# A change to a kernel

A Trainium2 kernel in Tile. Each change is traced through the code before it is run; then its result is given, and at the end why.

## The inputs

From the reference program:

~~~python
D_MODEL = 4096
BATCH = 1
SEQ = 256
DEPTH = 1
PLE_DIM = 256
EPS = 1e-6
NEG_INF = -1e30
MLA_HEADS = 16
Q_LORA = 1024
KV_LORA = 512
QK_NOPE = 128
QK_ROPE = 64
V_HEAD = 128
MLA_WIDTH = MLA_HEADS * V_HEAD
ROPE_THETA = 10000.0
Q_BLOCK = 128
DIL_HEADS = 16
DIL_HEAD_DIM = 128
DIL_WIDTH = DIL_HEADS * DIL_HEAD_DIM
DIL_PATTERNS = ((128, 1), (512, 4), (2048, 16))
ALIBI_MAX_BIAS = 8.0
MIX_WIDTH = MLA_WIDTH + DIL_WIDTH
IN_SPLITS = (Q_LORA, KV_LORA, QK_ROPE, MLA_WIDTH, DIL_WIDTH, DIL_WIDTH, DIL_WIDTH, DIL_WIDTH)
IN_WIDTH = sum(IN_SPLITS)
kernel_name = 'hybrid_mla_dilated_encoder_layer'
_drawn_inputs = setup_inputs
def setup_inputs(seed: int = 0) -> dict:
    key = jax.random.key(seed)
    ks = jax.random.split(key, 16)
    def dense(k, shape):
        return jax.random.normal(k, shape, jnp.float32) * shape[-2] ** -0.5
    def gain(k, shape):
        return 1.0 + 0.1 * jax.random.normal(k, shape, jnp.float32)
    return {
        'x': jax.random.normal(ks[0], (BATCH, SEQ, D_MODEL), jnp.float32),
        'p': jax.random.normal(ks[1], (DEPTH, BATCH, SEQ, PLE_DIM), jnp.float32),
        'positions': jnp.broadcast_to(jnp.arange(SEQ, dtype=jnp.int32)[None, :], (BATCH, SEQ)),
        'g_mix': gain(ks[2], (DEPTH, D_MODEL)),
        'w_in': dense(ks[3], (DEPTH, D_MODEL, IN_WIDTH)),
        'g_q_latent': gain(ks[4], (DEPTH, Q_LORA)),
        'w_uq': dense(ks[5], (DEPTH, Q_LORA, MLA_HEADS * (QK_NOPE + QK_ROPE))),
        'g_kv_latent': gain(ks[6], (DEPTH, KV_LORA)),
        'w_ukv': dense(ks[7], (DEPTH, KV_LORA, MLA_HEADS * (QK_NOPE + V_HEAD))),
        'g_out_mla': gain(ks[8], (DEPTH, MLA_WIDTH)),
        'g_out_dil': gain(ks[9], (DEPTH, DIL_WIDTH)),
        'w_out': dense(ks[10], (DEPTH, MIX_WIDTH, D_MODEL)),
        'w_ple': dense(ks[11], (DEPTH, PLE_DIM, D_MODEL)),
        'g_ple': gain(ks[12], (DEPTH, D_MODEL)),
        'w_ple_gate': dense(ks[13], (DEPTH, D_MODEL, D_MODEL)),
        'g_final': gain(ks[14], (D_MODEL,)),
    }
def setup_inputs(seed=0):
    import zlib
    import numpy as np
    out = dict(_drawn_inputs(seed))
    spreads = {}
    factors = {'g_ple': 3.513}
    for name, (base, spread) in spreads.items():
        noise = np.random.default_rng([zlib.crc32(name.encode()), seed]).standard_normal(out[name].shape)
        drawn = base * np.exp(spread * noise) if base else spread * noise
        out[name] = jnp.asarray(drawn.astype(out[name].dtype))
    for name, factor in factors.items():
        out[name] = (out[name] * factor).astype(out[name].dtype)
    return out
~~~

## The kernel

This version passes the check below. Parts that the changes do not touch are left out, as marked.

~~~python
import math
from contextlib import ExitStack
import numpy as np
import concourse.bass as bass
import concourse.tile as tile
from concourse import mybir
from concourse.masks import make_identity
from concourse._compat import with_exitstack
F32 = mybir.dt.float32
F32R = mybir.dt.float32r
I32 = mybir.dt.int32
AF = mybir.ActivationFunctionType
ALU = mybir.AluOpType
AX = mybir.AxisListType
P = 128
S = 256
NT = S // P
DM = 4096
HEADS = 16
Q_LORA, KV_LORA, NOPE, ROPE, HD = 1024, 512, 128, 64, 128
WIDTH = HEADS * HD
# ... lines 22 to 25 left out
OFF_GA = Q_LORA + KV_LORA + ROPE
OFF_Q, OFF_K, OFF_V, OFF_GB = (OFF_GA + i * WIDTH for i in range(1, 5))
# ... lines 28 to 31 left out
    half = ROPE // 2
# ... lines 33 to 36 left out
    both = np.stack([dist, n]).reshape(2, NT, P, S).transpose(2, 0, 1, 3)
# ... lines 38 to 45 left out
    for _ in range(n):
# ... lines 47 to 52 left out
class Chunk:
    def __init__(self, src, nk, n, lhs, banks, done, needs=lambda j: (), per=2, ts=(0, 1), keep=None):
        self.src, self.nk, self.n, self.lhs, self.banks = src, nk, n, lhs, banks
        self.done, self.needs, self.per, self.ts, self.keep = done, needs, per, ts, keep
        self.ps = None
@with_exitstack
def encoder_layer(ctx: ExitStack, tc: tile.TileContext, x, p, positions, g_mix, w_in, g_q_latent, w_uq,
# ... lines 60 to 63 left out
    w_in, w_uq, w_ukv, w_out, w_ple, w_ple_gate = (w[0] for w in (w_in, w_uq, w_ukv, w_out, w_ple, w_ple_gate))
    cp = ctx.enter_context(tc.tile_pool(name="cp", bufs=1))
    wp = ctx.enter_context(tc.tile_pool(name="wp", bufs=3))
    sp = ctx.enter_context(tc.tile_pool(name="sp", bufs=1))
    pp = ctx.enter_context(tc.tile_pool(name="pp", bufs=1, space=bass.MemoryType.PSUM))
    ctx.enter_context(tc.manual_schedule())
    names = {}
    def slot(tag, shape, dtype=F32):
        names[tag] = names.get(tag, 0) + 1
        return sp.tile([P, *shape], dtype, tag=tag, name=f"{tag}_{names[tag]}")
    def bank(tag, shape, bufs=1):
        names[tag] = names.get(tag, 0) + 1
        return pp.tile([P, *shape], F32, tag=tag, name=f"{tag}_{names[tag]}", bufs=bufs)
    turns = ["t0", "t1"]
    def turn_bank(shape):
        turns.append(turns.pop(0))
        return bank(turns[-1], shape)
    def plain(t):
        return t.bitcast(F32)
    def split(hi, lo, src, scale=None):
        if scale is None:
            nc.scalar.activation(hi, src, AF.Copy)
            nc.vector.tensor_tensor(lo, src, plain(hi), op=ALU.subtract)
        else:
            nc.scalar.activation(hi, src, AF.Copy, scale=scale)
            nc.vector.scalar_tensor_tensor(lo, src, scale, plain(hi), op0=ALU.mult, op1=ALU.subtract)
    def split_rows(hi, lo, src, scale):
        n = src.shape[1]
        for k in range(n):
            nc.scalar.activation(hi[:, k], src[:, k], AF.Copy, scale=scale[:, k:k + 1])
        for k in range(n):
            nc.vector.scalar_tensor_tensor(lo[:, k], src[:, k], scale[:, k:k + 1], plain(hi[:, k]), op0=ALU.mult,
                                           op1=ALU.subtract)
    def mm(ps, a, b, start, stop):
        (ah, al), (bh, bl) = a, b
        nc.tensor.matmul(ps, ah, bh, start=start, stop=False)
        nc.tensor.matmul(ps, ah, bl, start=False, stop=False)
        nc.tensor.matmul(ps, al, bh, start=False, stop=stop)
    ident = cp.tile([P, P], F32, name="ident")
# ... lines 103 to 105 left out
    st = cp.tile([P, 128], F32, name="st")
    taken = [0]
    def stat(n):
        lo = taken[0]
        taken[0] += n
        assert taken[0] <= 128
        return st[:, lo:lo + n]
# ... lines 113 to 116 left out
    G, at = {"mix": gT[:, :32]}, 0
    for key, g, n in rows:
        nc.gpsimd.dma_start(gains[at:at + n, 1, :], g[0].rearrange("(k p) -> k p", p=P))
        G[key] = gT[:, 32 + at:32 + at + n]
# ... lines 121 to 127 left out
    def turn_gains(i, at, n):
        tp = turn_bank([2 * S])
# ... lines 130 to 134 left out
    def rotary_tables():
        half = ROPE // 2
# ... lines 137 to 162 left out
    def rotate(dst, src, tmp, h):
        half = ROPE // 2
        for t in range(NT):
            c = cc[:, t].unsqueeze(1).to_broadcast([P, h, ROPE])
            s1 = ss[:, t, :half].unsqueeze(1).to_broadcast([P, h, half])
            s2 = ss[:, t, half:].unsqueeze(1).to_broadcast([P, h, half])
            nc.gpsimd.tensor_tensor(dst[:, t], src[:, t], c, op=ALU.mult)
            nc.gpsimd.tensor_tensor(tmp[:, t, :, :half], src[:, t, :, half:], s1, op=ALU.mult)
            nc.gpsimd.tensor_tensor(tmp[:, t, :, half:], src[:, t, :, :half], s2, op=ALU.mult)
        nc.gpsimd.tensor_tensor(dst, dst, tmp, op=ALU.add)
    rs_a, rs_b = stat(NT), stat(NT)
    def rsqrt_mean(dst, total, n):
        w = dst.shape[1]
        a, t = rs_a[:, :w], rs_b[:, :w]
        nc.vector.tensor_scalar(a, total, 1.0 / n, EPS, op0=ALU.mult, op1=ALU.add)
        bits = dst.bitcast(I32)
        nc.vector.tensor_scalar(bits, a.bitcast(I32), 1, None, op0=ALU.logical_shift_right)
        nc.vector.tensor_scalar(bits, bits, -1.0, float(0x5F3759DF), op0=ALU.mult, op1=ALU.add)
        for _ in range(3):
            yield
            nc.vector.scalar_tensor_tensor(t, dst, -0.5, dst, op0=ALU.mult, op1=ALU.mult)
            nc.vector.tensor_tensor(t, t, a, op=ALU.mult)
            nc.vector.scalar_tensor_tensor(dst, t, 1.5, dst, op0=ALU.add, op1=ALU.mult)
    flags, urgent, waiting, running = set(), [], [], []
    ticks = [0, -9]
    def spawn(task):
        urgent.append(task)
    def advance():
        ticks[0] += 1
        if waiting and len(running) < 5 and ticks[0] - ticks[1] >= 2 and waiting[0][0] <= flags:
            running.append(waiting.pop(0)[1])
            ticks[1] = ticks[0]
        for pool in (urgent, running):
# ... lines 196 to 202 stand in the diff
    xjunk = slot("T4", [2, 512])
    def load_x(i):
        xs[i] = slot(f"T{i % 4}", [NT, 512])
        for o in (0, 256) if i == 0 else (0,):
            n = 256 if i == 0 else 512
            nc.sync.dma_start(xs[i][:, :, o:o + n],
                              x[:, 512 * i + o:512 * i + o + n].rearrange("(t p) k -> p t k", p=P))
            yield
    def x_turn(b, tps):
        for k in range(2):
            for t in range(NT):
                c = (2 * (b % 2) + k) * P
                nc.tensor.transpose(tps[k][:, t * P:(t + 1) * P], xs[b // 2][:, t, c:c + P], ident)
    def x_square(b):
        i, o = divmod(b, 2)
        if o:
            nc.scalar.activation(xjunk[:, 0], xs[i][:, o], AF.Square, accum_out=sq[:, o, i:i + 1])
        else:
            nc.vector.scalar_tensor_tensor(xjunk[:, 1], xs[i][:, o], 1.0, xs[i][:, o], op0=ALU.mult, op1=ALU.mult,
                                           accum_out=sq[:, o, i:i + 1])
    def x_bank(b):
# ... lines 224 to 230 stand in the diff
        tot = stat(NT)
        nc.vector.tensor_reduce(tot, sq, axis=AX.X, op=ALU.add)
        yield from rsqrt_mean(rx, tot, DM)
# ... lines 234 to 240 stand in the diff
    T7 = {}
    sums = stat(NT * 6).rearrange("p (c t) -> p c t", t=NT)
    def turn_c(bs):
        for b in bs:
            tp = turn_bank([2, S])
            for k in range(2):
                for t in range(NT):
                    nc.tensor.transpose(tp[:, k, t * P:(t + 1) * P], c_tok[t][:, (2 * b + k) * P:(2 * b + k + 1) * P],
                                        ident)
            yield
            key, o = ("q", 2 * b) if b < 4 else ("kv", 2 * b - 8)
            split_rows(*(q[:, o:o + 2] for q in cT[key]), tp, G[key][:, o:o + 2])
            yield
    def done_a(i):
        def task(ps):
            if i == 0:
                yield from x_stats()
                for t in range(NT):
                    c_tok.append(slot(f"B{t}", [OFF_GA]))
                qh, ql = slot("B4", [8, S], F32R), slot("B5", [8, S], F32R)
                kv = slot("B6", [2, 4, S], F32R)
                cT["q"], cT["kv"] = (qh, ql), (kv[:, 0], kv[:, 1])
            for t in range(NT):
                dst = c_tok[t][:, 400 * i:400 * (i + 1)]
                if t:
                    nc.vector.tensor_scalar(dst, ps[t], rx[:, t:t + 1], None, op0=ALU.mult)
                else:
                    nc.scalar.activation(dst, ps[t], AF.Copy, scale=rx[:, t:t + 1])
            yield
            if i == 3:
                spawn(latents())
# ... lines 272 to 274 left out
            for lo, hi in zip(ends, ends[1:]):
                c = 4 if lo == Q_LORA else 5 if lo > Q_LORA else i
                for t in range(NT):
                    nc.scalar.activation(junk[:, :hi - lo], c_tok[t][:, lo:hi], AF.Square,
                                         accum_out=sums[:, c, t:t + 1])
# ... lines 280 to 284 left out
            if i == 3:
                tot = stat(2 * NT).rearrange("p (a t) -> p a t", a=2)
# ... lines 287 to 294 left out
    def latents():
# ... lines 296 to 303 left out
        for _ in range(3):
            yield
        tp = turn_bank([2, S])
# ... lines 307 to 314 left out
    def attend(h, q_src, k_src, pe, v, y, dil):
        tp = turn_bank([4, P])
# ... lines 317 to 326 left out
        for t in range(NT):
# ... lines 328 to 330 left out
            if pe is not None:
                both = pe[0]()[:, t * P:(t + 1) * P]
# ... lines 333 to 361 left out
        tp = turn_bank([NT, S])
# ... lines 363 to 383 left out
        def task(ps):
            q = slot("T5", [NT, 2, NOPE + ROPE])
            kq = slot("T6", [1024])
            pairs[i] = {"q": q, "kq": kq}
            for t in range(NT):
                nc.scalar.activation(q[:, t].rearrange("p h c -> p (h c)"), ps[t], AF.Copy, scale=rqs[:, t:t + 1])
            both = kq[:, 512:].rearrange("p (t h d r) -> p t h d r", t=NT, h=2, d=2)
            rotate(both[:, :, :, 0], q[:, :, :, NOPE:], both[:, :, :, 1], 2)
            yield
            yield
            nc.scalar.activation(both[:, :, :, 1], both[:, :, :, 0], AF.Copy)
            yield
            tp = turn_bank([2, S])
            for h in range(2):
                for t in range(NT):
                    nc.tensor.transpose(tp[:, h, t * P:(t + 1) * P], both[:, t, h].rearrange("p d r -> p (d r)"),
                                        ident)
            yield
            pe = slot("Q0", [2, S], F32R)
            nc.scalar.activation(pe, tp, AF.Copy)
            nc.vector.tensor_tensor(pe[ROPE:], tp[ROPE:], plain(pe[ROPE:]), op=ALU.subtract)
            pairs[i]["pe"] = pe
            flags.add(("uq", i))
        return task
    def done_uk(i):
        def task(ps):
# ... lines 410 to 422 left out
            for hh in range(2):
                h = 2 * i + hh
                waiting.append(({("uq", i)}, attend(
# ... lines 426 to 429 left out
                    lambda kt, hh=hh: tuple(v[:, j, kt, hh] for j in range(2)),
# ... lines 431 to 435 left out
    us, yT = {}, {}
    ry = {0: stat(NT), 1: stat(NT)}
    def y_stats(dil):
# ... lines 439 to 441 left out
        tp = turn_bank([2 * S])
# ... lines 443 to 448 left out
    def done_gate(dil, c):
        def task(ps):
# ... lines 451 to 465 left out
            for b in range(2):
                w = u[:, :, S * b:S * (b + 1)]
                tp = turn_bank([2, S])
# ... lines 469 to 472 left out
                for k in range(2):
                    kt = 2 * b + k
# ... lines 475 to 481 left out
            else:
                both = slot(f"B{4 * dil + c}", [2, 4, S], F32R)
# ... lines 484 to 490 left out
    class Two:
        def __init__(self, tiles):
            self.tiles = tiles
# ... lines 494 to 496 left out
    def done_d(i, g):
        def task(ps):
            if i == 0:
                grp["qk"] = slot("B5", [2, NT, 512])
            if i == 0 and g == 0:
                E["d"] = slot("T7", [2, NT, S])
                nc.gpsimd.dma_start(E["d"], c_dist)
            if i < 2:
                for t in range(NT):
                    sc = (rx if i else rxq)[:, t:t + 1]
                    dst = grp["qk"][:, i, t]
                    if t:
                        nc.vector.tensor_scalar(dst, ps[t], sc, None, op0=ALU.mult)
                    else:
                        nc.scalar.activation(dst, ps[t], AF.Copy, scale=sc)
                yield
                return
            if g in (0, 2):
                yb[g // 2] = slot("B6", [8, S]) if g == 0 else Two([slot(b, [4, S]) for b in ("B7a", "B7b")])
            v = slot("B4", [2, NT, 512], F32R)
            for t in range(NT):
                split(v[:, 0, t], v[:, 1, t], ps[t], rx[:, t:t + 1])
            qk = grp["qk"]
            for hh in range(4):
                h = 4 * g + hh
                cols = slice(hh * HD, (hh + 1) * HD)
                waiting.append((set(), attend(
                    h,
                    lambda t, cols=cols: qk[:, 0, t, cols],
                    lambda t, cols=cols: qk[:, 1, t, cols],
                    None,
                    lambda kt, cols=cols: tuple(v[:, j, kt, cols] for j in range(2)),
                    y_rows(yb, h), True)))
            yield
# ... lines 531 to 537 stand in the diff
    def need_y(j):
        return [("yT", kt // 16, (kt // 4) % 4) for kt in (2 * j, 2 * j + 1)]
# ... lines 540 to 578 stand in the diff
                    self.left[m] = self.left.get(m, 0) + (1 if kind == "fast" else 2)
        def product(self, m, a, b):
            first = m not in self.ps
            if first:
                self.ps[m] = bank(self.TAGS[m], [Q])
            self.left[m] -= 1
            mm(self.ps[m], a, b, first, self.left[m] == 0)
        def load(self, kt):
            r = wp.tile([P, 2, Q], F32, tag="raw", name=f"raw_{kt}", bufs=RAW)
            nc.sync.dma_start(r.rearrange("p a b -> p (a b)"), self.w[kt * P:(kt + 1) * P, :])
            return r
        def plain_step(self, kt):
            box = []
            def run(hi, lo):
                a = [tuple(q[:, t * P:(t + 1) * P] for q in self.lhs(kt)) for t in range(NT)]
                for m, t, h in (("M2", 0, 0), ("X", 1, 1), ("M3", 0, 1), ("M4", 1, 0)):
                    self.product(m, a[t], (hi[:, h], lo[:, h]))
            def both(hi, lo):
                split(hi, lo, box[0])
            return [Step(lambda: box.append(self.load(kt)), both, run, self.needs(kt), 1)]
        def fast_steps(self, j):
            r, T = [], []
            (A11, A21), (A12, A22) = [[lambda k=k, t=t: tuple(q[:, t * P:(t + 1) * P] for q in self.lhs(k))
                                       for t in range(NT)] for k in (2 * j, 2 * j + 1)]
            S = lambda n: (lambda: self.sums[j][n])
# ... lines 604 to 610 stand in the diff
                split(hi[:, 0], lo[:, 0], r[0][:, 0])
            def split2(hi, lo):
                t = T[0]
                nc.scalar.activation(hi, r[1], AF.Copy)
                sub(t[:, 2], r[1][:, 1], t[:, 0])
                sub(t[:, 3], r[1][:, 0], t[:, 2])
                nc.vector.tensor_tensor(lo, r[1], plain(hi), op=ALU.subtract)
            def run(*which):
                def go(hi, lo):
# ... lines 620 to 641 stand in the diff
                two(ALU.subtract, u[:, 2], a[:, 1], a[:, 0])
                two(ALU.subtract, u[:, 3], a[:, 2], u[:, 1])
                yield
# ... lines 645 to 653 stand in the diff
    FAST, WIDE = 6, 3
    zs = {}
    def z_dst(j):
        if j == 0:
            whole = slot("B0", [2, 2 * Q], F32R)
            pT.append(whole[:, 0].rearrange("p (a k t) -> p a k t", a=2, k=2))
            zs[0] = whole[:, 1].rearrange("p (a i c) -> p a i c", a=2, i=4)
        elif j in (1, 3):
            both = slot(f"B{2 + j // 2}", [2, 2, 4, P], F32R)
            zs[j], zs[j + 1] = both[:, 0], both[:, 1]
        elif j == 5:
            zs[5] = slot("B7a", [2, 4, P], F32R)
            rest = slot("B7b", [2, Q])
# ... lines 667 to 679 stand in the diff
    P4 = {}
    WIDE_PLE = {(0, 0): "m0", (0, 1): "s", (1, 0): "o", (1, 1): "t0"}
    def wide_ple(k):
        ps = {}
        def step(kt):
            box = []
            def load():
                box.append(wp.tile([P, 2, Q], F32, tag="raw", name=f"raw_e{kt}", bufs=RAW))
                nc.sync.dma_start(box[0].rearrange("p a b -> p (a b)"),
                                  w_ple[kt * P:(kt + 1) * P, 1024 * k:1024 * (k + 1)])
            def run(hi, lo):
                for (t, h), tag in WIDE_PLE.items():
                    if kt == 0:
                        ps[t, h] = bank(tag, [Q])
                    mm(ps[t, h], tuple(pT[0][:, i, kt, t * P:(t + 1) * P] for i in range(2)), (hi[:, h], lo[:, h]),
                       kt == 0, kt == 1)
                if kt:
                    spawn(out())
            return Step(load, lambda hi, lo: split(hi, lo, box[0]), run, ["pT", ("mid", k)], 1)
        def out():
            for at in WIDE_PLE:
                nc.scalar.activation(P4[at], ps[at], AF.Copy)
                if at[1]:
                    yield
        return [step(0), step(1)]
    def wide_mid(k, blk):
        def task():
            e = blk.e = slot("B1", [4, Q])
            ps = blk.ps
            nc.scalar.activation(e[:, 0], ps["M1"], AF.Copy)
            for d, a, b in ((3, 0, "M6"), (1, 3, "M5"), (2, 3, "M7"), (3, 2, "M5")):
                nc.vector.tensor_tensor(e[:, d], e[:, a], ps[b], op=ALU.add)
            flags.add(("mid", k))
            yield
        return task
    def wide_done(k, blk):
        def task():
            e, ps = blk.e, blk.ps
            quarters = ((0, 0, 0, "M2"), (3, 1, 1, "X"), (1, 0, 1, "M3"), (2, 1, 0, "M4"))
            for i, t, h, m in quarters:
                nc.vector.tensor_tensor(e[:, i], e[:, i], ps[m], op=ALU.add)
            yield
            for n in range(6):
                for i, t, h, m in quarters[n:n + 1]:
                    nc.scalar.activation(e[:, i], e[:, i], AF.Tanh, scale=r1h[:, t:t + 1])
                for i, t, h, m in quarters[n - 1:n] if n else ():
                    u, xc = e[:, i], x1[2 * k + h][:, t]
                    nc.vector.scalar_tensor_tensor(u, u, 1.0, P4[t, h], op0=ALU.add, op1=ALU.mult)
                    nc.vector.tensor_tensor(xc, u, xc, op=ALU.add)
                for i, t, h, m in quarters[n - 2:n - 1] if n > 1 else ():
                    xc = x1[2 * k + h][:, t]
                    nc.scalar.activation(e[:, i], xc, AF.Square, accum_out=ss2[:, t, 2 * k + h:2 * k + h + 1])
                yield
        return task
    def load_p():
        ptok = slot("B4", [NT, PLE])
        nc.gpsimd.dma_start(ptok, p.rearrange("(t p) c -> p t c", p=P))
        pt = pT[0]
        P4[0, 0] = slot("Q0", [Q])
        P4[0, 1] = junk
        yield
        yield
        tp = turn_bank([2, S])
        for k in range(2):
            for t in range(NT):
                nc.tensor.transpose(tp[:, k, t * P:(t + 1) * P], ptok[:, t, k * P:(k + 1) * P], ident)
        yield
        split(pt[:, 0], pt[:, 1], tp, 0.5)
        flags.add("pT")
    def done_p(c):
        def task(ps):
            ple[c] = ps
            yield
# ... lines 753 to 757 left out
    def done_g(c, ts=(0, 1)):
        lo, n = blocks[c]
        def task(ps):
# ... lines 761 to 766 left out
            for t in ts:
                u, xc = U[t][:, :n], x_cols(lo, n, t)
# ... lines 769 to 772 left out
            for t in ts:
                u, xc = U[t][:, :n], x_cols(lo, n, t)
# ... lines 775 to 777 left out
                else:
                    nc.vector.scalar_tensor_tensor(u, xc, 1.0, xc, op0=ALU.mult, op1=ALU.mult,
                                                   accum_out=ss2[:, t, 8:9])
# ... lines 781 to 794 left out
    def finish(t):
# ... lines 796 to 801 left out
        for _ in range(3):
# ... lines 803 to 806 left out
        for c in range(8):
            xc = x1[c][:, t]
# ... lines 809 to 812 left out
            elif c % 3 == 1:
                nc.scalar.activation(xc, xc, AF.Copy, scale=r)
            else:
                nc.vector.tensor_scalar(xc, xc, r, None, op0=ALU.mult)
            nc.sync.dma_start(out[t * P:(t + 1) * P, 512 * c:512 * (c + 1)], xc)
            if t == 0:
                yield
    M = ("m0", "m1"), ("m2", "m3")
    turn = [0]
    def banks():
        turn[0] ^= 1
        return M[turn[0]]
    steps = []
    def add(ch, lo=0, hi=None):
        steps.extend((ch, j) for j in range(lo, ch.nk // ch.per if hi is None else hi))
    def cols(w, lo, n):
        return w[:, lo:lo + n]
    def from_x(lo, n, done):
        return Chunk(cols(w_in, lo, n), 32, n, lhs_x, banks(), done)
    for i in range(4):
        add(from_x(400 * i, 400, done_a(i)))
    add(from_x(OFF_GA, 512, done_gate(0, 0)))
    ga1 = from_x(OFF_GA + 512, 512, done_gate(0, 1))
    other = banks()
    for i in range(8):
        add(ga1, 2 * i, 2 * i + 1)
        add(Chunk(cols(w_uq, 384 * i, 384), 8, 384, lhs_c("q"), other, done_uq(i), lambda j: ["latents"]))
        add(ga1, 2 * i + 1, 2 * i + 2)
        add(Chunk(cols(w_ukv, 512 * i, 512), 4, 512, lhs_c("kv"), other, done_uk(i), lambda j: ["latents"]))
    for c in (2, 3):
        add(from_x(OFF_GA + 512 * c, 512, done_gate(0, c)))
# ... lines 844 to 886 stand in the diff
    for c, (lo, n) in enumerate(blocks):
        if c < 2 * WIDE:
            continue
        w, per = cols(w_ple_gate, lo, n), 1024 // n
        small = embed(c, lo, n, tail_banks[c][1])
        def gate(done, **k):
            return Chunk(w, 32, n, lhs_x1, tail_banks[c][0], done,
                         lambda j, per=per: [("x1T", kt // 4) for kt in range(per * j, per * (j + 1))], per=per, **k)
        if c < 8:
            g = gate(done_g(c))
            half = 12 // per
            add(g, 0, half)
            add(small)
            add(g, half)
        else:
            add(small)
            for t in range(NT):
                add(gate(done_g(c, (t,)), ts=(t,), keep=(stay, t == 0)))
    raw, halves = {}, {}
# ... lines 906 to 912 stand in the diff
            self.frees = 0 if kept_before else 1
            self.own = kept_before or ch.keep and j < len(kept)
        def fetch(self):
            ch, j, i = self.ch, self.j, self.i
            raw[i] = wp.tile([P, ch.per, ch.n], F32, tag="raw", name=f"raw{i}", bufs=RAW)
            w = ch.per * P
            for k in range(ch.per) if i == 0 else (slice(None),):
                src = ch.src[w * j:w * (j + 1), :].rearrange("(k p) n -> p k n", p=P)
                nc.sync.dma_start(raw[i][:, k], src[:, k])
        def halves(self):
            ch, j = self.ch, self.j
            if ch.keep and not ch.keep[1]:
                return ch.keep[0][j]
            if ch.keep and j < len(kept):
                if len(kept[j]) == 2:
# ... lines 928 to 935 stand in the diff
                return
# ... lines 937 to 943 stand in the diff
        def run(self, hi, lo):
            ch, j = self.ch, self.j
            if j == 0:
                ch.ps = [bank(b, [512]) for b in ch.banks]
            for k in range(ch.per):
                kt = ch.per * j + k
                a = ch.lhs(kt)
                for t in ch.ts:
                    mm(ch.ps[t][:, :ch.n], tuple(q[:, t * P:(t + 1) * P] for q in a), (hi[:, k], lo[:, k]),
                       kt == 0, kt == ch.nk - 1)
# ... lines 954 to 967 stand in the diff
            st = steps[fetched[0]]
            n = 0 if st.load is None else 2 if isinstance(st.load, tuple) else 1
            if held[0] + n > RAW:
                return
            if n:
                for f in st.load if n == 2 else (st.load,):
                    f()
            held[0] += n
            fetched[0] += 1
    def convert(upto):
        while converted[0] < min(upto, len(steps)):
            i = converted[0]
# ... lines 980 to 987 stand in the diff
            converted[0] += 1
            fetch(upto + 3)
    loads = [step for i in range(8) for step in [load_x(i)]]
    next(loads[0])
    fetch(1)
    next(loads[0])
    next(loads[1])
    fetch(3)
    next(loads[2])
    fetch(4)
    warm = junk.bitcast(mybir.dt.bfloat16)
    nc.vector.memset(junk, 0.0)
    def warm_up(n):
        w = bank("m2", [512])
        for _ in range(n):
            nc.tensor.matmul(w, warm[:, :P], warm[:, :512], start=True, stop=True)
    warm_up(WARM[0])
    for _ in turn_gains(0, 0, 32):
        pass
    first = [turn_bank([S]) for _ in range(2)]
    x_turn(0, first)
    warm_up(WARM[1])
    convert(AHEAD)
    for i, step in enumerate(steps):
        if i in hooks:
# ... lines 1013 to 1024 stand in the diff
            x_bank(i + 1)
        if i == 1:
            x_square(0)
        convert(lead + 1)
        if i == 18:
            spawn(turn_gains(1, 32, n_rows))
        if i == 24:
            spawn(rotary_tables())
        if i == 64 + 16 + 64 + 32:
            spawn(y_stats(0))
        if i == 64 + 16 + 64 + 32 + 192:
            spawn(y_stats(1))
        n = 0
        while not all(f in flags for f in step.needs):
            advance()
            n += 1
# ... lines 1041 to 1046 stand in the diff
    while urgent or running or waiting:
        advance()
_INS = ['x', 'p', 'positions', 'g_mix', 'w_in', 'g_q_latent', 'w_uq', 'g_kv_latent', 'w_ukv', 'g_out_mla',
        'g_out_dil', 'w_out', 'w_ple', 'g_ple', 'w_ple_gate', 'g_final']
def kernel(**inputs):
    import concourse.bacc as _bacc
    from concourse.bass_utils import run_bass_kernel_spmd as _run
    nc = _bacc.Bacc("TRN2", target_bir_lowering=False, num_devices=1)
    arrays, args = {}, []
    for name, a in [(n, np.ascontiguousarray(inputs[n])) for n in _INS] + list(constants().items()):
        arrays[f"in_{name}_dram"] = a
        args.append(nc.dram_tensor(f"in_{name}_dram", a.shape, mybir.dt.from_np(a.dtype), kind="ExternalInput").ap())
    o = nc.dram_tensor("out_0_dram", (1, S, DM), F32, kind="ExternalOutput").ap()
# ... lines 1060 to 1063 left out
~~~

## The check

Each version is built for the chip and then run in the instruction-level simulator with its race detector on. The run must end, and the outputs must be finite and agree with the reference within bounds. A version can fail by a data race, a semaphore race, a deadlock, NaN or inf, wrong values, a read of memory that it has not written, or a refusal by the build. The simulator fills memory that was never written with NaN and refuses most reads of bytes that still belong to an earlier tile. Tile gives a tile its slot at its first write; tiles of one tag take their slots in the order in which the code first writes them, while other ready work may be reordered; a deadlock over slots is found when the kernel is built.

## Change 1, to the kernel above

~~~diff
--- before.py
+++ after.py
@@ -196,7 +196,7 @@
             for task in list(pool):
                 if next(task, "end") == "end":
                     pool.remove(task)
-    xT = [slot("A_hi", [32, S], F32R), slot("A_lo", [32, S], F32R)]
+    xT = [[slot(f"A{half}{i}", [8, S], F32R) for half in "hl"] for i in range(4)]
     xs, sq = {}, stat(NT * 8).rearrange("p (t c) -> p t c", t=NT)
     junk = cp.tile([P, 512], F32, name="junk")
     acc = cp.tile([P, S], F32, name="acc")
@@ -224,7 +224,8 @@
         tp = turn_bank([2, S])
         x_turn(b, (tp[:, 0], tp[:, 1]))
         kts = slice(2 * b, 2 * b + 2)
-        split_rows(xT[0][:, kts], xT[1][:, kts], tp, G["mix"][:, kts])
+        at = slice(2 * b % 8, 2 * b % 8 + 2)
+        split_rows(*(q[:, at] for q in xT[b // 4]), tp, G["mix"][:, kts])
         x_square(b)
     rx, rxq, rxh = stat(NT), stat(NT), stat(NT)
     def x_stats():
@@ -234,7 +235,7 @@
         nc.vector.tensor_scalar(rxq, rx, HD ** -0.5, None, op0=ALU.mult)
         nc.vector.tensor_scalar(rxh, rx, 0.5, None, op0=ALU.mult)
     def lhs_x(kt):
-        return xT[0][:, kt], xT[1][:, kt]
+        return tuple(q[:, kt % 8] for q in xT[kt // 8])
     c_tok = []
     rq, rqs, rkv = stat(NT), stat(NT), stat(NT)
     cT = {}
@@ -531,7 +532,7 @@
         return task
     x1 = {}
     ss1, ss2 = (stat(NT * n).rearrange("p (t c) -> p t c", t=NT) for n in (8, 9))
-    x1T = []
+    x1T = {}
     r1h, r2 = stat(NT), stat(NT)
     def lhs_y(kt):
         return tuple(q[:, kt % 4] for q in yT[kt // 4])
@@ -540,39 +541,48 @@
     def load_res(c):
         x1[c] = slot(f"T{c}", [NT, 512])
         nc.gpsimd.dma_start(x1[c], x[:, 512 * c:512 * (c + 1)].rearrange("(t p) k -> p t k", p=P))
+    def x1_piece(c):
+        k = c // 2
+        if k not in x1T:
+            x1T[k] = [slot(f"A{half}{3 - k}", [8, S], F32R) for half in "hl"]
+        return [q[:, 4 * (c % 2):4 * (c % 2) + 4] for q in x1T[k]]
+    def x1_turn(c):
+        hi, lo = x1_piece(c)
+        for b in range(2):
+            tp = turn_bank([2, S])
+            for k in range(2):
+                for t in range(NT):
+                    col = (2 * b + k) * P
+                    nc.tensor.transpose(tp[:, k, t * P:(t + 1) * P], x1[c][:, t, col:col + P], ident)
+            yield
+            kts = slice(4 * c + 2 * b, 4 * c + 2 * b + 2)
+            split_rows(hi[:, 2 * b:2 * b + 2], lo[:, 2 * b:2 * b + 2], tp, G["ple"][:, kts])
+        flags.add(("x1T", c))
+        if c == 7:
+            tot = stat(NT)
+            nc.vector.tensor_reduce(tot, ss1, axis=AX.X, op=ALU.add)
+            yield from rsqrt_mean(r1h, tot, DM)
+            nc.vector.tensor_scalar(r1h, r1h, 0.5, None, op0=ALU.mult)
+            flags.add("r1")
     def done_o(c):
         def task(ps):
-            if c == 0:
-                x1T.extend([slot("A_hi", [32, S], F32R), slot("A_lo", [32, S], F32R)])
             for t in range(NT):
                 nc.vector.tensor_tensor(x1[c][:, t], ps[t], x1[c][:, t], op=ALU.add)
                 nc.scalar.activation(junk, x1[c][:, t], AF.Square, accum_out=ss1[:, t, c:c + 1])
             yield
-            for b in range(2):
-                tp = turn_bank([2, S])
-                for k in range(2):
-                    for t in range(NT):
-                        col = (2 * b + k) * P
-                        nc.tensor.transpose(tp[:, k, t * P:(t + 1) * P], x1[c][:, t, col:col + P], ident)
-                yield
-                kts = slice(4 * c + 2 * b, 4 * c + 2 * b + 2)
-                split_rows(x1T[0][:, kts], x1T[1][:, kts], tp, G["ple"][:, kts])
-            flags.add(("x1T", c))
-            if c == 7:
-                tot = stat(NT)
-                nc.vector.tensor_reduce(tot, ss1, axis=AX.X, op=ALU.add)
-                yield from rsqrt_mean(r1h, tot, DM)
-                nc.vector.tensor_scalar(r1h, r1h, 0.5, None, op0=ALU.mult)
-                flags.add("r1")
+            yield from x1_turn(c)
         return task
+    WP = ["wp"] * 3
     class Step:
         def __init__(self, load, split, run, needs=(), frees=0):
             self.load, self.split, self.run, self.needs, self.frees, self.after = load, split, run, needs, frees, None
+            self.ring = WP
     Q = 512
     class Block:
         TAGS = dict(M1="m0", M2="m1", M3="m2", M4="m3", M5="s", M6="o", M7="t0", X="t1")
-        def __init__(self, w, lhs, sums, order, needs):
-            self.w, self.lhs, self.sums, self.needs = w, lhs, sums, needs
+        def __init__(self, w, lhs, sums, name, order, needs, tmp, ring):
+            self.w, self.lhs, self.sums, self.name, self.needs, self.tmp = w, lhs, sums, name, needs, tmp
+            self.ring = ring
             self.ps, self.left = {}, {}
             for kind, _ in order:
                 for m in ("M1", "M5", "M7", "M6", "M4", "M2", "M3") if kind == "fast" else ("M2", "X", "M3", "M4"):
@@ -604,7 +614,7 @@
             def sub(dst, a, b):
                 nc.vector.tensor_tensor(dst, a, b, op=ALU.subtract)
             def split1(hi, lo):
-                T.append(slot("B4", [4, Q]))
+                T.append(slot(self.tmp, [4, Q]))
                 t = T[0]
                 sub(t[:, 0], r[0][:, 1], r[0][:, 0])
                 sub(t[:, 1], r[0][:, 1], r[1][:, 1])
@@ -620,22 +630,21 @@
                     for i, (m, a) in enumerate(which):
                         self.product(m, a(), (hi[:, i], lo[:, i]))
                 return go
-            needs = [*self.needs(2 * j), *self.needs(2 * j + 1), ("sums", j)]
+            needs = [*self.needs(2 * j), *self.needs(2 * j + 1), (self.name, j)]
             return [
                 Step(tuple(lambda k=k: r.append(self.load(k)) for k in (2 * j, 2 * j + 1)), split1, run(("M1", A11)), needs, 1),
                 Step(None, split2, run(("M2", A12), ("M3", S(3))), needs, 1),
                 Step(None, lambda hi, lo: split(hi, lo, T[0][:, :2]), run(("M5", S(0)), ("M7", S(2))), needs, 0),
                 Step(None, lambda hi, lo: split(hi, lo, T[0][:, 2:]), run(("M6", S(1)), ("M4", A22)), needs, 0),
             ]
-    def add_sums(n, lhs, dst, tmp):
-        out = {}
+    def add_sums(n, pair, dst, tmp, name, out):
         def task():
             def two(op, d, a, b):
                 nc.vector.tensor_tensor(d, a, b, op=op)
             w = slot(tmp, [2, 8, P])
             for j in range(n):
                 a, u = w[:, j % 2, :4], w[:, j % 2, 4:]
-                hi, lo = (q[:, 2 * j:2 * j + 2].rearrange("p k (t c) -> p (k t) c", t=NT) for q in lhs)
+                hi, lo = (q.rearrange("p k (t c) -> p (k t) c", t=NT) for q in pair(j))
                 two(ALU.add, a, plain(hi), plain(lo))
                 two(ALU.add, u[:, 0], a[:, 1], a[:, 3])
                 two(ALU.subtract, u[:, 1], u[:, 0], a[:, 0])
@@ -645,9 +654,51 @@
                 d = dst(j)
                 split(d[:, 0], d[:, 1], u)
                 out[j] = [(d[:, 0, i], d[:, 1, i]) for i in range(4)]
-                flags.add(("sums", j))
-                yield
-        return out, task
+                flags.add((name, j))
+                yield
+        return task()
+    y_s, zy = {}, {}
+    WIDE_O, FAST_O = 3, 6
+    def zy_dst(j):
+        if j % 2 == 0:
+            both = slot(("Ah0", "Al0", "Ah1")[j // 2], [2, 2, 4, P], F32R)
+            zy[j], zy[j + 1] = both[:, 0], both[:, 1]
+        return zy[j]
+    def y_sums():
+        return add_sums(FAST_O, lambda j: [q[:, 2 * (j % 2):2 * (j % 2) + 2] for q in yT[j // 2]], zy_dst, "Al1",
+                        "y_sums", y_s)
+    def out_mid(k, blk):
+        def task():
+            ps, u = blk.ps, slot("Q0", [Q])
+            x11, x21, x12, x22 = (x1[2 * k + h][:, t] for h in range(2) for t in range(NT))
+            def add(d, a, b):
+                nc.vector.tensor_tensor(d, a, b, op=ALU.add)
+            nc.scalar.activation(u, ps["M1"], AF.Copy)
+            add(x11, x11, ps["M1"])
+            add(u, u, ps["M6"])
+            add(x12, x12, ps["M5"])
+            add(x12, x12, u)
+            yield
+            add(u, u, ps["M7"])
+            add(x22, x22, ps["M5"])
+            add(x21, x21, u)
+            add(x22, x22, u)
+            yield
+        return task
+    def out_done(k, blk):
+        def task():
+            quarters = ((0, 0, "M2"), (1, 1, "X"), (0, 1, "M3"), (1, 0, "M4"))
+            for t, h, m in quarters:
+                xc = x1[2 * k + h][:, t]
+                nc.vector.tensor_tensor(xc, xc, blk.ps[m], op=ALU.add)
+            yield
+            turns_ = [x1_turn(2 * k + h) for h in range(2)]
+            for h in range(2):
+                for t in range(NT):
+                    c = 2 * k + h
+                    nc.scalar.activation(junk, x1[c][:, t], AF.Square, accum_out=ss1[:, t, c:c + 1])
+                yield from turns_[h]
+        return task
     pT, ple, gF, U = [], {}, [], []
     part2 = [stat(1) for _ in range(NT)]
     blocks = [(512 * c, 512) for c in range(7)] + [(3584, 256), (3840, 256)]
@@ -667,13 +718,11 @@
             P4[1, 0], P4[1, 1] = rest[:, 0], rest[:, 1]
         return zs[j]
     def lhs_x1(kt):
-        return x1T[0][:, kt], x1T[1][:, kt]
+        return tuple(q[:, kt % 8] for q in x1T[kt // 8])
     x1_s = {}
     def x1_sums():
-        got, task = add_sums(FAST, x1T, z_dst, "B1")
-        for _ in task():
-            x1_s.update(got)
-            yield
+        return add_sums(FAST, lambda j: [q[:, 2 * (j % 4):2 * (j % 4) + 2] for q in x1T[j // 4]], z_dst, "B1",
+                        "x1_sums", x1_s)
     def load_g(i):
         gF.append(slot(f"B{2 + i}", [2048]))
         nc.gpsimd.dma_start(gF[i], g_final[2048 * i:2048 * (i + 1)].unsqueeze(0).to_broadcast([P, 2048]))
@@ -844,43 +893,67 @@
     for g in range(4):
         for i, off in enumerate((OFF_Q, OFF_K, OFF_V)):
             add(from_x(off + 512 * g, 512, done_d(i, g)))
+    hooks = {}
     for c in range(4):
-        add(from_x(OFF_GB + 512 * c, 512, done_gate(1, c)))
-    hooks = {}
-    for c in range(8):
-        hooks[len(steps)] = lambda c=c: load_res(c)
+        if c == 3:
+            hooks[len(steps) + 9] = lambda: spawn(y_sums())
+        ch = from_x(OFF_GB + 512 * c, 512, done_gate(1, c))
+        if c == 3:
+            ch.banks = ("o", "s")
+        add(ch)
+    def mix(shape):
+        n = shape.count("S")
+        fast, plain_ = iter(range(n)), iter(range(n, 16))
+        return [("ple", 0) if x == "e" else ("fast", next(fast)) if x == "S" else ("plain", next(plain_)) for x in shape]
+    def lay(blk, order, mid, done, ple=None):
+        last = max(i for i, o in enumerate(order) if o[0] == "fast")
+        for i, (kind, j) in enumerate(order):
+            if kind == "fast":
+                new = blk.fast_steps(j)
+            elif kind == "ple":
+                new = ple
+            else:
+                new = [x for kt in (2 * j, 2 * j + 1) for x in blk.plain_step(kt)]
+            if i == last:
+                new[-1].after = mid
+            if i == len(order) - 1:
+                new[-1].after = done
+            for x in new:
+                x.ring = blk.ring
+            steps.extend(new)
+    def hook(at, f):
+        assert at not in hooks
+        hooks[at] = f
+    def only(*tags):
+        def go():
+            turns[:] = tags
+        return go
+    for k in range(WIDE_O):
+        hook(len(steps), only("t0", "m0"))
+        for h in range(2):
+            hook(len(steps) + 4 + h, lambda c=2 * k + h: load_res(c))
+        order = mix("CCCSCSCSCSCSCSCC" if k < 2 else "CCCSCCSCCSCCSCCC")
+        blk = Block(w_out[:, 1024 * k:1024 * (k + 1)], lhs_y, y_s, "y_sums", order, lambda kt: need_y(kt // 2), "Al1",
+                    WP + (["Ah2", "Al2"] if k < 2 else [("T6", "T7")]))
+        lay(blk, order, out_mid(k, blk), out_done(k, blk))
+    for c in (6, 7):
+        hook(len(steps), lambda c=c: (load_res(c), only("t0", "t1")()))
         if c == 7:
-            hooks[len(steps) + 6] = lambda: spawn(x1_sums())
-            hooks[len(steps) + 11] = lambda: spawn(load_p())
-        add(Chunk(cols(w_out, 512 * c, 512), 32, 512, lhs_y, banks() if c < 7 else ("o", "s"), done_o(c), need_y))
+            hook(len(steps) + 6, lambda: spawn(x1_sums()))
+            hook(len(steps) + 11, lambda: spawn(load_p()))
+        add(Chunk(cols(w_out, 512 * c, 512), 32, 512, lhs_y, ("m0", "s") if c == 6 else ("o", "m1"), done_o(c), need_y))
     kept = [("B1",), ("B4",), ("B5",), ("B6",), ("B7a", "B7b")]
     stay = []
     def embed(c, lo, n, tags):
         return Chunk(cols(w_ple, lo, n), 2, n, lambda kt: (pT[0][:, 0, kt], pT[0][:, 1, kt]), tags, done_p(c),
                      lambda j: ["pT"])
-    def wide(k, order):
-        blk = Block(w_ple_gate[:, 1024 * k:1024 * (k + 1)], lhs_x1, x1_s, [o for o in order if o[0] != "ple"],
-                    lambda kt: [("x1T", kt // 4)])
-        last = max(i for i, o in enumerate(order) if o[0] == "fast")
-        for i, (kind, j) in enumerate(order):
-            if kind == "fast":
-                new = blk.fast_steps(j)
-            elif kind == "ple":
-                new = wide_ple(k)
-            else:
-                new = [x for kt in (2 * j, 2 * j + 1) for x in blk.plain_step(kt)]
-            if i == last:
-                new[-1].after = wide_mid(k, blk)
-            if i == len(order) - 1:
-                new[-1].after = wide_done(k, blk)
-            steps.extend(new)
-    def mix(shape):
-        fast, plain_ = iter(range(FAST)), iter(range(FAST, 16))
-        return [("ple", 0) if x == "e" else ("fast", next(fast)) if x == "S" else ("plain", next(plain_)) for x in shape]
-    wide_at = len(steps)
-    hooks[wide_at] = lambda: turns.remove("t1") or turns.append("m0")
     for k in range(WIDE):
-        wide(k, mix("CCCSCSCSCSCSCSCeC"))
+        if k == 0:
+            hook(len(steps), only("t0", "m0"))
+        order = mix("CCCSCSCSCSCSCSCeC")
+        blk = Block(w_ple_gate[:, 1024 * k:1024 * (k + 1)], lhs_x1, x1_s, "x1_sums", [o for o in order if o[0] != "ple"],
+                    lambda kt: [("x1T", kt // 4)], "B4", WP + ["B5", "B6"])
+        lay(blk, order, wide_mid(k, blk), wide_done(k, blk), wide_ple(k))
     wide_end = len(steps)
     hooks[wide_end + 2] = lambda: (load_g(0), load_g(1), spawn(late_gains()))
     tail_banks = {6: (("m0", "s"), ("o", "t0")), 7: (("m1", "m3"), ("m2", "t1")), 8: (("m0", "s"), ("o", "t0"))}
@@ -906,7 +979,7 @@
     RAW, AHEAD = 4, 2
     class Old(Step):
         def __init__(self, i, ch, j):
-            self.i, self.ch, self.j, self.frees = i, ch, j, 0
+            self.i, self.ch, self.j, self.ring = i, ch, j, WP
             self.needs, self.after = ch.needs(j), None
             kept_before = ch.keep and not ch.keep[1]
             self.load = None if kept_before else self.fetch
@@ -928,8 +1001,7 @@
                     return tuple(slot(b, [ch.per, ch.n], F32R) for b in kept[j])
                 both = slot(kept[j][0], [2, ch.per, ch.n], F32R)
                 return both[:, 0], both[:, 1]
-            return (wp.tile([P, ch.per, ch.n], F32R, tag="hi", name=f"hi{self.i}", bufs=3),
-                    wp.tile([P, ch.per, ch.n], F32R, tag="lo", name=f"lo{self.i}", bufs=3))
+            return None
         def split(self, hi, lo):
             ch, i = self.ch, self.i
             if ch.keep and not ch.keep[1]:
@@ -937,7 +1009,7 @@
             r = raw.pop(i)
             for k in range(ch.per) if i == 0 else (slice(None),):
                 if i == 0:
-                    split(xT[0][:, k], xT[1][:, k], first[k], G["mix"][:, k:k + 1])
+                    split(*lhs_x(k), first[k], G["mix"][:, k:k + 1])
                 split(hi[:, k], lo[:, k], r[:, k])
             if ch.keep:
                 ch.keep[0].append((hi, lo))
@@ -954,14 +1026,25 @@
             if ch.per * (j + 1) == ch.nk:
                 self.after = lambda: ch.done([q[:, :ch.n] for q in ch.ps])
     steps = [Old(i, *x) if isinstance(x, tuple) else x for i, x in enumerate(steps)]
-    ring = [0]
-    def wide_halves():
-        n = ring[0] = ring[0] + 1
-        if n % 5 < 3:
-            return (wp.tile([P, 2, 512], F32R, tag="hi", name=f"hi_{n}", bufs=3),
-                    wp.tile([P, 2, 512], F32R, tag="lo", name=f"lo_{n}", bufs=3))
-        both = slot(f"B{n % 5 + 2}", [2, 2, 512], F32R)
+    RING = 3
+    at, users = [0], {}
+    def tiles(i, st):
+        ring = st.ring
+        n = at[0] % len(ring)
+        tag = ring[n]
+        seen = users.setdefault(tag, [])
+        if len(seen) >= (RING if tag == "wp" else 1) and seen[-RING if tag == "wp" else -1] > ran[0]:
+            return None
+        at[0] = (n + 1) % len(ring)
+        seen.append(i)
+        shape = [st.ch.per, st.ch.n] if isinstance(st, Old) else [2, 512]
+        if tag == "wp":
+            return tuple(wp.tile([P, *shape], F32R, tag=q, name=f"{q}{i}", bufs=RING) for q in ("hi", "lo"))
+        if isinstance(tag, tuple):
+            return tuple(slot(q, shape, F32R) for q in tag)
+        both = slot(tag, [2, *shape], F32R)
         return both[:, 0], both[:, 1]
+    ran = [-1]
     fetched, held, converted = [0], [0], [0]
     def fetch(upto):
         while fetched[0] < min(upto, len(steps)):
@@ -980,8 +1063,10 @@
             fetch(i + 1)
             assert fetched[0] > i
             st = steps[i]
-            wide_ = not isinstance(st, Old)
-            hi, lo = wide_halves() if wide_ else st.halves()
+            got = (st.halves() if isinstance(st, Old) else None) or tiles(i, st)
+            if got is None:
+                return
+            hi, lo = got
             st.split(hi, lo)
             halves[i] = hi, lo
             held[0] -= st.frees
@@ -1013,12 +1098,13 @@
             hooks[i]()
         if i < 16 and i % 2 == 0 and 3 + i // 2 < 8:
             next(loads[3 + i // 2])
-        lead = i + AHEAD + (2 if wide_at <= i < wide_end else max(0, min(3, i - (len(steps) - 25))))
+        lead = i + AHEAD + (3 if len(step.ring) > 3 else max(0, min(3, i - (len(steps) - 25))))
         fetch(lead + 3)
         early = step.after is not None and not isinstance(step, Old)
         if early:
             assert all(f in flags for f in step.needs), i
             step.run(*halves.pop(i))
+            ran[0] = i
             spawn(step.after())
             advance()
         if i + 1 < 16:
@@ -1041,6 +1127,7 @@
             assert n < 200, (i, step.needs)
         if not early:
             step.run(*halves.pop(i))
+            ran[0] = i
             if step.after:
                 spawn(step.after())
             advance()
~~~

### Trace

1. The diff in order.
   - xT: A_hi/A_lo (32 KiB each) become Ah0–3/Al0–3 of [8,S] (8 KiB each); the total is unchanged. `x_bank`, `lhs_x` and the i==0 split are re-indexed.
   - x1T becomes a dict of pieces in A{h,l}{3-k}; `x1_turn` is taken out of `done_o`.
   - `Step.ring`; `Block` gains name, tmp and ring.
   - `add_sums` takes `pair`, `name` and `out`. New `y_sums`: temporary in "Al1", results in Ah0, Al0, Ah1.
   - `out_mid` (Q0) and `out_done`.
   - `x1_sums` is rewritten over `add_sums`.
   - Schedule: hook +9 in gate (1,3), whose banks become ("o","s"); three w_out Blocks with tmp "Al1" and rings Ah2, Al2 or (T6,T7); chunks 6 and 7 on other banks; the wide blocks go through `lay`.
   - `tiles()` with a guard on `ran`; lead +3 for long rings; `ran[0] = i`.

2. Indices of xT. b=0: piece 0, slice 0:2. b=5: piece 1, slice 2:4. b=15: piece 3, slice 6:8. `lhs_x(31)` reads piece 3, column 7. For x1T, c=0 gives piece 0 in Ah3/Al3, c=3 gives piece 1 columns 4:8, and c=7 gives piece 3 in Ah0/Al0. `lhs_x1(kt)` matches, so each column is written under the name it is read by.

3. Block arithmetic. The old order gives t0h0=M1+M2, t0h1=M1+M6+M5+M3, t1h0=M1+M6+M7+M4 and t1h1=M1+M6+M7+M5+X. In `out_mid`, x11 gets M1; u=M1+M6; x12 gets M5+u; u+=M7; x22 gets M5+u; x21 gets u. `out_done` adds M2, X, M3 and M4 to the same quarters. Each VectorE add has one PSUM input, which satisfies the Trainium skill's PSUM page (at most one tensor input from PSUM). The sums agree.

4. Order strings. "CCCSCSCSCSCSCSCC" has 6 S and 10 C; "CCCSCCSCCSCCSCCC" has 4 S and 12 C. Each covers 16 pairs, and plain pairs start at 6 or 4 as `mix` counts.

5. Can `out_done`'s transposes meet M1 (m0) or M7 (t0) of the next Block? The first advance comes at the last step, with the adds only. The advances of the next block's steps 0 to 3 do the transposes on t0, m0, t0, m0; step 4's does the last split. M1 starts at local step 6 and M7 at step 8. The banks are read out before then.

6. Can an early step lack its halves? It needs conversion during iteration i-1, when ran=i-2. With 3 wp slots, `seen[-3]` is at most i-3, and Ah2/Al2 were last used at least five steps back in their ring. A previous early step has already set ran to i-1. The pop finds its entry.

7. x1T over ring tiles. Piece 1 (Ah2/Al2) is first written by `x1_turn(2)` after block 1, while block 2's ring holds T6/T7 instead. Piece 2 (Ah1/Al1) is written after block 2. `load_res(6)` comes after block 2's last run, and Old steps use WP. These reuses follow the last use in code order.

8. Start of `y_sums`. Step counts: 64+16+64+32=176, +192=368, agreeing with the constants of the two `y_stats` spawns. Gate (1,3) occupies 416–431 and the hook is at 425. Steps 416–423 read kt 0–15, so xT pieces 0 and 1 have had their last reads issued. Ah0, Al0, Ah1 and Al1 are free to be taken there.

9. How long does `y_sums` hold its Al1 tile? `w = slot(tmp, [2, 8, P])` is used for all j. Each j yields once after `two(ALU.subtract, u[:, 3], a[:, 2], u[:, 1])` and once after `flags.add((name, j))`. The second part still reads w through `split(d[:, 0], d[:, 1], u)`. Six trips therefore need 12 advances. Each iteration advances once after its run: A1 at 425, A7 at 431, A8 at 432, A9 at 433, A10 at 434, A12 at 436. Extra advances come only from unmet needs. Gate steps have none, and steps 432–435 need only ("yT",0,3), a flag of the MLA half whose statistics were spawned at 176. The exact moment of that flag lies in omitted lines, but nothing printed delays it over 250 steps.

10. When is Al1 next taken? Block 0 starts at 432; CCC fills 432–437; the first fast step is 438. `split1` does `T.append(slot(self.tmp, [4, Q]))` with tmp "Al1", then `sub(t[:, 0], r[0][:, 1], r[0][:, 0])` on VectorE. It runs at conversion, not at step 438's run. With a ring of 5, lead=i+5 and `convert(lead+1)` reaches index i+5, so 438 is in range at i=433.

11. Does the guard in `tiles` postpone it? The 432 earlier conversions leave at[0]=0. Thus 432, 433 and 434 take wp, 435 takes Ah2, 436 takes Al2, and 437 and 438 take wp. For 438, seen ends 433, 434, 437, so seen[-3]=433. At i=433, ran=432 and None is returned. At i=434, ran=433 and the conversion goes through. This corrects step 10 by one iteration: T is first written at i=434, before that iteration's advance, after A9 only.

12. Does the raw guard postpone it further? `fetch(i + 1)` needs two of four raw buffers for 438. Conversion in order has freed all earlier raws if 438 was not yet fetched, and the assertion demands the fetch. The guard in `tiles` watches wp and ring tags, never Al1 as a temporary. `split1` does not check the ("y_sums", j) flags either; those gate only `run`. Nothing postpones it.

13. State at i=434. `y_sums` has done j=0..3 and the first half of j=4. The code then writes the new Al1 tile T. Only afterwards, at A10, does it read u of j=4 from the old w; at A11 and A12 it writes and reads w for j=5. Pool `sp` has bufs=1, so T's first write must wait for w's release, which depends on all of w's accesses.

14. Can those accesses overtake? They include VectorE instructions (`two`, and the subtract in `split`) issued after T's `sub` on the same engine. The Trainium skill's PSUM page says that the VectorE queue is strict FIFO. The kernel is inside `tc.manual_schedule()`, which points to engines keeping the written order. Then `sub` waits for w, and w's last uses stand behind `sub`. If the scheduler could move ready work forward, the j=4 and j=5 instructions would be ready and the cycle would dissolve. The care in `tiles` not to take a slot before its user has run fits the kept order.

15. Remaining places. Gate (1,3) on "o" and "s" needs all attends past those banks by 416; the last four heads are queued near 367 and about 48 advances follow, though the attend body is omitted. `done_gate(1,3)` around t1 and m0 is omitted as well. Chunk 6 (m0,s) and chunk 7 (o,m1) take banks that their tasks have read out.

16. Weighing. Arithmetic, indices and bank turns agree. The one finding is Al1: `y_sums` needs until iteration 436, while the first fast split takes the tag at 434. In written order this is a slot cycle on VectorE, met when the kernel is built. The forecast is a deadlock, with a remaining chance that reordering resolves it.

Verdict before the run: it deadlocks (chance of passing: 23 in 100).

### Result

The version deadlocked.

~~~text
DeadlockException: Deadlock detected!
Tile Al1_3_10263 (needed by I-10264, InstTensorTensor from kernel.py::615) is waiting for a slot of tag 'Al1' of pool 'sp' (bufs=1); all of that tag's slots are held by Al1_2_10064.
Tile raw_2_10322 (needed by I-10323, InstDMACopy from kernel.py::598) is waiting for a slot of tag 'raw' of pool 'wp' (bufs=4); all of that tag's slots are held by raw_0_10213, raw_18_10268, raw_19_10293, raw_1_10215.
Tile m0_14_10372 (needed by I-10373, InstMatmult from kernel.py::99) is waiting for a slot of tag 'm0' of pool 'pp' (bufs=1); all of that tag's slots are held by m0_13_10342.
If the tiles on a line above must be live at the same time, raise bufs= for their tag or give some of them another tag.
  line 1147, in kernel: with tile.TileContext(nc) as tc:
~~~

## Trying a fix

Step 13 found it: `Al1_2` is `w` of `y_sums`, and `Al1_3` is the `T` that `split1` writes at line 615. The `raw_2` and `m0_14` lines follow from that. The temporary needs a slot idle until `x1_turn(0)`: `Al3`, once step 431 has read it.

~~~diff
--- before.py
+++ after.py
@@ -666,5 +666,5 @@
         return zy[j]
     def y_sums():
-        return add_sums(FAST_O, lambda j: [q[:, 2 * (j % 2):2 * (j % 2) + 2] for q in yT[j // 2]], zy_dst, "Al1",
+        return add_sums(FAST_O, lambda j: [q[:, 2 * (j % 2):2 * (j % 2) + 2] for q in yT[j // 2]], zy_dst, "Al3",
                         "y_sums", y_s)
     def out_mid(k, blk):
@@ -897,5 +897,5 @@
     for c in range(4):
         if c == 3:
-            hooks[len(steps) + 9] = lambda: spawn(y_sums())
+            hooks[len(steps) + 15] = lambda: spawn(y_sums())
         ch = from_x(OFF_GB + 512 * c, 512, done_gate(1, c))
         if c == 3:
~~~

The sums now run over the advances of iterations 431 to 442. `Al3` is first written after step 431's run and is retaken only by `x1_turn(0)`, after block 0 ends at 463. Flag j=0 is set at 432, ahead of step 438, and later pairs keep their lead. `Al1` is left to `T`. Both tiles are 8 KiB, so space is unchanged. The risk left is a later fault that this deadlock hid, in the omitted gate or attend lines. Chance of passing: 83 in 100.

The patched version passed the check.

The pass confirms that a separate scratch slot ends the deadlock. The moved tag and the later hook were tried only together, and the patched version was not run on a chip. The forecast's "after block 0 ends at 463" is wrong: six S of four steps and ten C of two make 44 steps, 432 to 475, which widens the margin. The patch cures the fault; `y_sums` gives up six iterations of overlap with gate (1,3).

## Why change 1 failed

A tag with one slot can pass to a new tile only when the old tile's accesses have all run, so none of them may stand behind the new tile's first write on the same engine, or behind anything that waits for that write. The single slot comes from the message and `bufs=1`, the kept order from `tc.manual_schedule()`. Before the change, `w_out` had no Blocks and no `y_sums`; `x1_sums` had "B1" as scratch and the wide Blocks had "B4", so sums and `split1` shared no tag.

On a chip. The build stops while the instructions are being ordered, so no program exists and nothing reaches a chip.

The trace in hindsight. Steps 9 to 13 decided it, and their counts hold: 368+48+9 = 425, the twelfth advance at 436, `seen[-3]` = 433. Step 3's "Each VectorE add has one PSUM input" is loose: the three adds of `u` into `x12`, `x21` and `x22` have none, which still keeps the limit of at most one. Step 9 leaned on left-out lines for the ("yT",0,3) flag, and step 14 left open whether ready work could overtake; the result settles that neither extra advances nor reordering rescued `w`. Step 15's omitted attend and gate bodies were doubts only; the patched version keeps their banks and passes.

To carry over. When a spread-out task's scratch shares a one-slot tag with a later stage's scratch, count the advances to the task's last access and compare them with the iteration where lookahead conversion, not the run, first writes the new tile. A ring's guard like the one in `tiles` does not watch scratch tags taken outside the ring, so for those the count has to be made by hand or the tag kept apart, as the patch does.
